# Phase-2 normalisation hand-off: PE filler and narrow-product order, and the ACT/DVE split of the transposed tiles

A Trainium2 kernel in raw Bass, reviewed for correctness before it was run.

## The reference

~~~python
import math
import jax, jax.numpy as jnp
from jax import lax
import numpy as np
D_MODEL = 1024
BATCH = 1
SEQ = 512
DEPTH = 2
CHUNK = 64
N_MIXERS = 2
HEAD_DIM_GDN = 128
N_HEADS_GDN = D_MODEL // HEAD_DIM_GDN
GDN_DIM = N_HEADS_GDN * HEAD_DIM_GDN
CONV_K = 4
HEAD_DIM_FOX = 64
N_HEADS_FOX = D_MODEL // HEAD_DIM_FOX
FOX_DIM = N_HEADS_FOX * HEAD_DIM_FOX
Q_BLOCK = 128
N_GROUPS = 4
EXPERTS_PER_GROUP = 8
TOP_K = 2
D_EXPERT = D_MODEL // 4
EPS = 1e-6
kernel_name = 'hybrid_gdn_fox_hmoe_adaln'
def rms_norm(x, gain=None):
    x32 = x.astype(jnp.float32)
    y = x32 * lax.rsqrt(jnp.mean(x32 * x32, axis=-1, keepdims=True) + EPS)
    if gain is not None:
        y = y * gain.astype(jnp.float32)
    return y.astype(x.dtype)
def l2_norm(x):
    x32 = x.astype(jnp.float32)
    return x32 * lax.rsqrt(jnp.sum(x32 * x32, axis=-1, keepdims=True) + EPS)
def causal_depthwise_conv(x, w):
    C = x.shape[-1]
    return lax.conv_general_dilated(
        x, w[:, None, :].astype(x.dtype), window_strides=(1,), padding=[(CONV_K - 1, 0)],
        dimension_numbers=('NWC', 'WIO', 'NWC'), feature_group_count=C)
def gated_delta_rule(q, k, v, log_alpha, beta):
    f32 = jnp.float32
    B, H, L, Dk = q.shape
    Dv = v.shape[-1]
    n = L // CHUNK
    q = (q.astype(f32) * Dk ** -0.5).reshape(B, H, n, CHUNK, Dk)
    k = k.astype(f32).reshape(B, H, n, CHUNK, Dk)
    v = v.astype(f32).reshape(B, H, n, CHUNK, Dv)
    beta = beta.astype(f32).reshape(B, H, n, CHUNK, 1)
    g = jnp.cumsum(log_alpha.astype(f32).reshape(B, H, n, CHUNK), axis=-1)
    diff = g[..., :, None] - g[..., None, :]
    incl = jnp.tril(jnp.ones((CHUNK, CHUNK), dtype=bool))
    strict = jnp.tril(jnp.ones((CHUNK, CHUNK), dtype=bool), -1)
    decay_incl = jnp.exp(jnp.where(incl, diff, -jnp.inf))
    decay_strict = jnp.where(strict, decay_incl, 0.0)
    kb = k * beta
    a_mat = jnp.einsum('bhnik,bhnjk->bhnij', kb, k) * decay_strict + jnp.eye(CHUNK, dtype=f32)
    u = lax.linalg.triangular_solve(a_mat, v * beta, left_side=True, lower=True)
    w = lax.linalg.triangular_solve(a_mat, kb * jnp.exp(g)[..., None], left_side=True, lower=True)
    qk = jnp.einsum('bhnik,bhnjk->bhnij', q, k) * decay_incl
    qg = q * jnp.exp(g)[..., None]
    g_last = g[..., -1]
    kd = k * jnp.exp(g_last[..., None] - g)[..., None]
    def step(S, xs):
        u_c, w_c, qg_c, qk_c, kd_c, gl_c = xs
        v_new = u_c - jnp.einsum('bhck,bhkv->bhcv', w_c, S)
        o_c = jnp.einsum('bhck,bhkv->bhcv', qg_c, S) + jnp.einsum('bhcs,bhsv->bhcv', qk_c, v_new)
        S = S * jnp.exp(gl_c)[..., None, None] + jnp.einsum('bhck,bhcv->bhkv', kd_c, v_new)
        return S, o_c
    xs = (jnp.moveaxis(u, 2, 0), jnp.moveaxis(w, 2, 0), jnp.moveaxis(qg, 2, 0),
          jnp.moveaxis(qk, 2, 0), jnp.moveaxis(kd, 2, 0), jnp.moveaxis(g_last, 2, 0))
    S0 = jnp.zeros((B, H, Dk, Dv), f32)
    _, o = lax.scan(step, S0, xs)
    return jnp.moveaxis(o, 0, 2).reshape(B, H, L, Dv)
def gdn_mixer(h, w_in, conv_w, a_log, dt_bias, o_gain, w_out):
    B, L, _ = h.shape
    proj = h @ w_in
    qkv, gate, a, b = jnp.split(proj, [3 * GDN_DIM, 4 * GDN_DIM, 4 * GDN_DIM + N_HEADS_GDN], axis=-1)
    qkv = jax.nn.silu(causal_depthwise_conv(qkv, conv_w))
    q, k, v = jnp.split(qkv, 3, axis=-1)
    to_heads = lambda t: t.reshape(B, L, N_HEADS_GDN, HEAD_DIM_GDN).transpose(0, 2, 1, 3)
    q = l2_norm(to_heads(q))
    k = l2_norm(to_heads(k))
    v = to_heads(v)
    beta = jax.nn.sigmoid(b.astype(jnp.float32)).transpose(0, 2, 1)
    log_alpha = (-jnp.exp(a_log.astype(jnp.float32))
                 * jax.nn.softplus(a.astype(jnp.float32) + dt_bias.astype(jnp.float32))).transpose(0, 2, 1)
    o = gated_delta_rule(q, k, v, log_alpha, beta).astype(h.dtype)
    o = o.transpose(0, 2, 1, 3)
    o = rms_norm(o, o_gain) * jax.nn.silu(gate.reshape(B, L, N_HEADS_GDN, HEAD_DIM_GDN))
    return o.reshape(B, L, GDN_DIM) @ w_out
def fox_mixer(h, w_in, b_f, q_gain, k_gain, w_out):
    B, L, _ = h.shape
    proj = h @ w_in
    q, k, v, g_out, f_logit = jnp.split(proj, [FOX_DIM, 2 * FOX_DIM, 3 * FOX_DIM, 4 * FOX_DIM], axis=-1)
    to_heads = lambda t: t.reshape(B, L, N_HEADS_FOX, HEAD_DIM_FOX)
    q = rms_norm(to_heads(q), q_gain).transpose(0, 2, 1, 3)
    k = rms_norm(to_heads(k), k_gain).transpose(0, 2, 1, 3)
    v = to_heads(v).transpose(0, 2, 1, 3)
    log_f = jax.nn.log_sigmoid(f_logit.astype(jnp.float32) + b_f.astype(jnp.float32))
    cum = jnp.cumsum(log_f, axis=1).transpose(0, 2, 1)
    scale = HEAD_DIM_FOX ** -0.5
    outs = []
    for blk in range(L // Q_BLOCK):
        q0 = blk * Q_BLOCK
        q1 = q0 + Q_BLOCK
        s = jnp.einsum('bhqd,bhkd->bhqk', q[:, :, q0:q1], k[:, :, :q1]).astype(jnp.float32) * scale
        s = s + cum[:, :, q0:q1, None] - cum[:, :, None, :q1]
        mask = jnp.arange(q1)[None, :] <= jnp.arange(q0, q1)[:, None]
        p = jax.nn.softmax(jnp.where(mask, s, -jnp.inf), axis=-1).astype(v.dtype)
        outs.append(jnp.einsum('bhqk,bhkd->bhqd', p, v[:, :, :q1]))
    o = jnp.concatenate(outs, axis=2).transpose(0, 2, 1, 3).reshape(B, L, FOX_DIM)
    o = o * jax.nn.sigmoid(g_out)
    return o @ w_out
def hier_moe(h, w_group, b_group, w_router, b_router, w_gate_up, w_down):
    B, L, D = h.shape
    t = h.reshape(-1, D)
    T = t.shape[0]
    f32 = jnp.float32
    g_prob = jax.nn.softmax((t @ w_group + b_group).astype(f32), axis=-1)
    g_p, g_idx = lax.top_k(g_prob, 1)
    e_logits = (t @ w_router + b_router).astype(f32).reshape(T, N_GROUPS, EXPERTS_PER_GROUP)
    e_sel = jnp.take_along_axis(e_logits, g_idx[:, :, None], axis=1)[:, 0]
    e_top, e_idx = lax.top_k(e_sel, TOP_K)
    e_w = jax.nn.softmax(e_top, axis=-1) * g_p
    e_comb = jnp.einsum('tk,tke->te', e_w, jax.nn.one_hot(e_idx, EXPERTS_PER_GROUP, dtype=f32))
    combine = (jax.nn.one_hot(g_idx[:, 0], N_GROUPS, dtype=f32)[:, :, None]
               * e_comb[:, None, :]).astype(h.dtype)
    y = jnp.zeros_like(t)
    for gi in range(N_GROUPS):
        hu = jnp.einsum('td,edf->tef', t, w_gate_up[gi])
        gate, up = jnp.split(hu, 2, axis=-1)
        act = jax.nn.silu(gate) * up * combine[:, gi, :, None]
        y = y + jnp.einsum('tef,efd->td', act, w_down[gi])
    return y.reshape(B, L, D)
def setup_inputs(seed: int = 0) -> dict:
    key = jax.random.key(seed)
    ks = jax.random.split(key, 24)
    nrm = lambda k, shape, s: jax.random.normal(k, shape, jnp.float32) * s
    n_a = (DEPTH + 1) // N_MIXERS
    n_b = DEPTH // N_MIXERS
    gdn_in = 4 * GDN_DIM + 2 * N_HEADS_GDN
    fox_in = 4 * FOX_DIM + N_HEADS_FOX
    dt = jnp.exp(jax.random.uniform(ks[7], (n_a, N_HEADS_GDN), jnp.float32,
                                    minval=math.log(1e-3), maxval=math.log(1e-1)))
    return {
        'x': nrm(ks[0], (BATCH, SEQ, D_MODEL), 1.0),
        'c': nrm(ks[1], (BATCH, D_MODEL), 1.0),
        'ada_w': nrm(ks[2], (DEPTH, D_MODEL, 6 * D_MODEL), 0.5 * D_MODEL ** -0.5),
        'ada_b': nrm(ks[3], (DEPTH, 6 * D_MODEL), 0.02),
        'gdn_w_in': nrm(ks[4], (n_a, D_MODEL, gdn_in), D_MODEL ** -0.5),
        'gdn_conv': nrm(ks[5], (n_a, CONV_K, 3 * GDN_DIM), CONV_K ** -0.5),
        'gdn_a_log': jnp.log(jax.random.uniform(ks[6], (n_a, N_HEADS_GDN), jnp.float32, minval=1.0, maxval=16.0)),
        'gdn_dt_bias': dt + jnp.log(-jnp.expm1(-dt)),
        'gdn_norm': 1.0 + nrm(ks[8], (n_a, HEAD_DIM_GDN), 0.02),
        'gdn_w_out': nrm(ks[9], (n_a, GDN_DIM, D_MODEL), GDN_DIM ** -0.5),
        'fox_w_in': nrm(ks[10], (n_b, D_MODEL, fox_in), D_MODEL ** -0.5),
        'fox_b_f': 3.0 + nrm(ks[11], (n_b, N_HEADS_FOX), 0.5),
        'fox_q_norm': 1.0 + nrm(ks[12], (n_b, HEAD_DIM_FOX), 0.02),
        'fox_k_norm': 1.0 + nrm(ks[13], (n_b, HEAD_DIM_FOX), 0.02),
        'fox_w_out': nrm(ks[14], (n_b, FOX_DIM, D_MODEL), FOX_DIM ** -0.5),
        'moe_w_group': nrm(ks[15], (DEPTH, D_MODEL, N_GROUPS), D_MODEL ** -0.5),
        'moe_b_group': nrm(ks[16], (DEPTH, N_GROUPS), 0.01),
        'moe_w_router': nrm(ks[17], (DEPTH, D_MODEL, N_GROUPS * EXPERTS_PER_GROUP), D_MODEL ** -0.5),
        'moe_b_router': nrm(ks[18], (DEPTH, N_GROUPS * EXPERTS_PER_GROUP), 0.01),
        'moe_w_gate_up': nrm(ks[19], (DEPTH, N_GROUPS, EXPERTS_PER_GROUP, D_MODEL, 2 * D_EXPERT), D_MODEL ** -0.5),
        'moe_w_down': nrm(ks[20], (DEPTH, N_GROUPS, EXPERTS_PER_GROUP, D_EXPERT, D_MODEL), D_EXPERT ** -0.5),
        'final_norm': 1.0 + nrm(ks[21], (D_MODEL,), 0.02),
    }
def reference(x, c, ada_w, ada_b, gdn_w_in, gdn_conv, gdn_a_log, gdn_dt_bias, gdn_norm, gdn_w_out,
              fox_w_in, fox_b_f, fox_q_norm, fox_k_norm, fox_w_out,
              moe_w_group, moe_b_group, moe_w_router, moe_b_router, moe_w_gate_up, moe_w_down,
              final_norm):
    c_act = jax.nn.silu(c)
    for i in range(DEPTH):
        ada = (c_act @ ada_w[i] + ada_b[i])[:, None, :]
        sh1, sc1, g1, sh2, sc2, g2 = jnp.split(ada, 6, axis=-1)
        h = rms_norm(x) * (1.0 + sc1) + sh1
        j = i // N_MIXERS
        if i % N_MIXERS == 0:
            y = gdn_mixer(h, gdn_w_in[j], gdn_conv[j], gdn_a_log[j], gdn_dt_bias[j], gdn_norm[j], gdn_w_out[j])
        else:
            y = fox_mixer(h, fox_w_in[j], fox_b_f[j], fox_q_norm[j], fox_k_norm[j], fox_w_out[j])
        x = x + g1 * y
        h = rms_norm(x) * (1.0 + sc2) + sh2
        x = x + g2 * hier_moe(h, moe_w_group[i], moe_b_group[i], moe_w_router[i], moe_b_router[i],
                              moe_w_gate_up[i], moe_w_down[i])
    return rms_norm(x, final_norm)
_drawn_inputs = setup_inputs
def setup_inputs(seed=0):
    import zlib
    import numpy as np
    out = dict(_drawn_inputs(seed))
    spreads = {}
    factors = {'gdn_norm': 6.449,
     'fox_b_f': 21.624,
     'fox_q_norm': 33.433,
     'fox_k_norm': 30.823,
     'moe_b_group': 30.096,
     'moe_b_router': 26.563,
     'final_norm': 7.515}
    for name, (base, spread) in spreads.items():
        noise = np.random.default_rng([zlib.crc32(name.encode()), seed]).standard_normal(out[name].shape)
        drawn = base * np.exp(spread * noise) if base else spread * noise
        out[name] = __import__('jax').numpy.asarray(drawn.astype(out[name].dtype))
    for name, factor in factors.items():
        out[name] = (out[name] * factor).astype(out[name].dtype)
    return out
~~~

## The kernel before

This version passed the check below.

Parts that the change does not touch are left out, as marked.

~~~python
from contextlib import ExitStack
import numpy as np
import concourse.bass as bass
from concourse import mybir
F32 = mybir.dt.float32
F32R = mybir.dt.float32r
I32 = mybir.dt.int32
ALU = mybir.AluOpType
ACT = mybir.ActivationFunctionType
AX_X = mybir.AxisListType.X
P = 128
T, D = 512, 1024
NT, KD = T // P, D // P
H = 8
NG, EPG = 4, 8
NE = NG * EPG
DE = 256
CONV = 4
LEVELS = 7
EPS = 1e-6
ADA_W = 256
ADA_FIRST = 8
ADA_PER_HEAD = 8
ADA_HEADS = 5
PIECES = ((), (0, 1), (2,), (3,), (4, 5), (6,), (7,))
NEG = -1e30
WO = 3 * NT
MIX_W = 16 * H // 2 + 16
C = 64
NB = T // C
MORE = 18
PAIRS = 8
FIRST = 5
SLOTS = 5
BIG = (4, 3, 2, 2, 2, 2, 2)
GROUPS = (3, 1, 4, 0, 5, 2, 6)
# ... lines 37 to 56 left out
ITEMS, RANK_AT, BASE, CAP = expert_plan()
NI, NP = len(ITEMS), len(RANK_AT)
ENDS = [max(s for s in range(NI) if p in ITEMS[s]) for p in range(NP)]
NO_ROW = 8192
GDN, FOX = 0, 1
# ... lines 62 to 83 left out
def build(nc, x, rows, ada_w, ada_b, gdn_w, gdn_ab, gdn_a_log, gdn_dt_bias, gdn_w_out,
          fox_w, fox_f, fox_b_f, fox_w_out, moe_rout_w, moe_rout_b, moe_w_gate_up, moe_w_down, final_norm, out):
    ctx = ExitStack()
    with ctx:
        def sb(name, shape, dt=F32):
            return ctx.enter_context(nc.sbuf_tensor(name, shape, dt))
# ... lines 90 to 93 left out
        def sem(name):
            return ctx.enter_context(nc.semaphore(name))
        def sems(name, n):
            return [sem(f"{name}{i}") for i in range(n)]
        ada_rows = nc.dram_tensor("ada_rows", (12, 4, ADA_W), F32, kind="Internal").ap()
        ada_row = lambda i: ada_rows[i:i + 1].rearrange("a j c -> a (j c)")
        h_rows = [nc.dram_tensor(f"h_rows{i}", (T, D), F32, kind="Internal").ap() for i in range(2)]
        x_rows = nc.dram_tensor("x_rows", (T, D), F32, kind="Internal").ap()
        cum_rows = nc.dram_tensor("cum_rows", (2 * H, T), F32, kind="Internal").ap()
        y_rows = [nc.dram_tensor(f"y_rows{i}", (4 * T, D // 2), F32, kind="Internal").ap() for i in range(2)]
        x_at = sb_next()
        X = sb("X", [P, NT, D])
        hT_at = sb_next()
        hT = sb("hT", [P, KD, T])
        wr_at = sb_next()
        Wr = sb("Wr", [P, 4, KD, 512])
# ... lines 110 to 133 left out
        abW = sb("abW", [P, KD, 2 * H])
        fW = sb("fW", [P, KD, 2 * H])
        taps = sb("taps", [P, 3 * CONV])
        iota_i = sb("iota_i", [P, NE], I32)
# ... lines 138 to 142 left out
        ada_bias = sb("ada_bias", [P, 2, ADA_W])
        modc = sb("modc", [P, 2, KD])
        ss = sb("ss", [P, NT])
        rstd = sb("rstd", [P, NT])
# ... lines 147 to 150 left out
        AR = 33 * 512
# ... lines 152 to 168 left out
        OT = cv(KD, T)
# ... lines 170 to 190 left out
        S = cv(P)
# ... lines 192 to 257 left out
        gidx_i = cv(4, 1, dt=I32)
        hT_rows = hT[:].rearrange("p k t -> p (k t)")
        down_w = [Dr[:, 0, :], Dr[:, 1, :], hT_rows[:, 0:2048], hT_rows[:, 2048:4096], shift_scale[:].rearrange("p s d -> p (s d)")]
        up_rows = [arena[:, 0:KD * T] if u is None else Wr[:, u].rearrange("p k n -> p (k n)") for u in (3, 1, None, 0, 2)]
# ... lines 262 to 264 left out
        Y = [arena[:, a:a + NT * D].rearrange("p (n d) -> p n d", n=NT) for a in (0, 8 * D)]
        PS = [ctx.enter_context(nc.psum_tensor(f"PS{i}", [P, 512], F32)) for i in range(8)]
# ... lines 267 to 318 left out
        M = {n: sem(f"moe_{n}") for n in ("xt_ps", "xt", "gu_ps", "sg", "ac", "at_ps", "at", "dn_ps", "yo", "cp_g", "cp_s")}
# ... lines 320 to 331 left out
        def _(sp):
# ... lines 333 to 353 left out
            load(bfb[:], fox_b_f[0].partition_broadcast(P), small2_in)
            load(fW[:], fox_f, small2_in)
            load(routB[:], moe_rout_b.partition_broadcast(P), small2_in)
            load(routW[:], moe_rout_w, small2_in)
# ... lines 358 to 405 left out
            def sublayer_rows(layer):
# ... lines 407 to 420 left out
                if layer == 0:
                    for j in range(2):
                        load(modc[:, j, :], ada_row(6 + j)[0].rearrange("(k p) -> p k", p=P), modc_in, slow=True)
            def experts(i):
                m = M
                B = i * NI
# ... lines 427 to 538 left out
        def _(pe):
# ... lines 540 to 542 left out
            def tile(ap, n):
                return ap[:, n * P:n * P + P]
            def busy(products):
                for _ in range(products):
                    mm(PS[7][:], ident[:], negmask[:, 0:4, :].rearrange("p l j -> p (l j)"), start=True, stop=True)
            def norm_transposes(phase, n):
                pe.wait_ge(n_h, 4 * phase + n + 1)
                if n >= 2:
# ... lines 551 to 555 left out
            def hT_ready(phase, n):
                pe.wait_ge(n_ta, 4 * phase + n + 1)
                pe.wait_ge(n_tb, 4 * phase + n + 1)
            def narrow(phase, tiles, w, width):
                for n in tiles:
                    hT_ready(phase, n)
                    if phase % 2 and n == 0:
                        pe.wait_ge(r_pos, 4 * (phase // 2) + 1)
                    for k in range(KD):
                        last = mm(PS[6][:, n * width:(n + 1) * width], tile(hT[:, k, :], n), w[:, k, :],
                                  start=(k == 0), stop=(k == KD - 1))
                return last
# ... lines 568 to 578 left out
            for a in range(ADA_FIRST):
# ... lines 580 to 582 left out
                if a in (1, 3):
                    norm_transposes(0, a - 1)
                    norm_transposes(0, a)
            pe.wait_ge(first_rows_ok, 2)
            for i in range(2):
# ... lines 588 to 591 left out
            for k in range(KD):
                pe.wait_ge(h_mod, k + 1)
                for n in range(NT):
                    last = mm(PS[6][:, n * 2 * H:(n + 1) * 2 * H], tile(hT[:, k, :], n), abW[:, k, :],
                              start=(k == 0 and n == 0), stop=(k == KD - 1 and n == NT - 1))
                last.then_inc(ab_ps, 1)
# ... lines 598 to 748 left out
            def out_projection(layer, w_sem, ready, ready_n):
# ... lines 750 to 756 left out
                for nh in range(2):
                    pe.wait_ge(w_sem[nh], (layer + 1) * MIX_W)
                    for n in range(NT):
# ... lines 760 to 767 left out
                        if u == NT + 2:
                            narrow(2 * layer + 1, [0], routW[:, layer], NG + NE)
                narrow(2 * layer + 1, [1], routW[:, layer], NG + NE)
                rows_turned(layer, NT - 1)
                narrow(2 * layer + 1, [2, 3], routW[:, layer], NG + NE).then_inc(r_ps, 1)
            def rows_turned(layer, n):
                phase = 2 * layer + 1
# ... lines 775 to 780 left out
            def experts(i):
                m = M
                B = i * NI
# ... lines 784 to 821 left out
                        for g in range(2):
                            for b in range(2):
                                at = C * k + 32 * b
                                last = mm(out_bank[C * g + 32 * b:C * g + 32 * b + 32, :], act_t[:, at:at + 32],
                                          ws[b][:, k * D + g * 512:k * D + g * 512 + 512], start=(k == 0), stop=(k == 1))
                    return last
                def loaded(sem_of, p, start):
                    per = len(range(p % SLOTS, NP, SLOTS))
                    pe.wait_ge(sem_of, start + 16 * (i * per + p // SLOTS + 1))
                def turn(e):
                    pe.wait_ge(m["xg"][e % 4], 16 * (e // 4 + 1) + 4 * B)
                    turn_rows(xg[e % 4], 2 + e % 2).then_inc(m["xt_ps"], 1)
                def gate_up(e):
                    u = e % 2
                    pe.wait_ge(m["xt"], B + e + 1)
                    for p in ITEMS[e]:
                        loaded(moe_w[p % SLOTS], p, moe_w_from[p % SLOTS])
                    ws = [up_w[p % SLOTS] for p in ITEMS[e]]
                    if len(ws) == 1:
                        gate_up_parts(PS[u], xgT[u], ws[0]).then_inc(m["gu_ps"], 1)
                    else:
                        gate_up_two(PS[u], xgT[u], ws).then_inc(m["gu_ps"], 1)
                def turn_act(e):
                    pe.wait_ge(m["ac"], B + e + 1)
                    tr(tile(PS[4], 0), ac[e % 2], ident[:]).then_inc(m["at_ps"], 1)
                def down(e):
                    u = e % 2
                    pe.wait_ge(m["at"], B + e + 1)
                    for p in ITEMS[e]:
                        loaded(moe_d[p % SLOTS], p, moe_d_from[p % SLOTS])
                    if e > 1:
                        pe.wait_ge(m["yo"], B + e - 1)
                    ws = [down_w[p % SLOTS] for p in ITEMS[e]]
                    if len(ws) == 1:
                        down_parts(PS[6 + u], acT[u], ws[0]).then_inc(m["dn_ps"], 1)
                    else:
                        down_two(PS[6 + u], acT[u], ws).then_inc(m["dn_ps"], 1)
                turn(0)
                gate_up(0)
                turn(1)
                for e in range(1, NI):
                    gate_up(e)
                    if e == 2:
                        slot_products(2, FIRST, NI, oh_item)
                    if e == 7:
                        slot_products(3, NI, NI + MORE, oh_item)
                    turn_act(e - 1)
                    if e < NI - 1:
                        turn(e + 1)
                    down(e - 1)
                turn_act(NI - 1)
                down(NI - 1)
                pe.wait_ge(idx_ok, 4 * i + 4)
                n_p = pe.value_load(nextra[0:1, 0:1], min_val=0, max_val=PAIRS)
                pairs[i] = n_p
                pe.wait_ge(m["yo"], B + NI)
                if i == 0:
                    pe.sem_inc(more_pe, 8)
                with pe.If(n_p > 0):
                    with pe.Fori(0, n_p) as j:
                        jj = so_far(pairs, i, j)
                        for u in range(2):
                            pe.wait_ge(more_xg[i][u], j * 16 + 16)
                            turn_rows(xg[u], 2 + u).then_inc(more_pe, 1)
                        for u in range(2):
                            pe.wait_ge(more_dve, jj * 6 + (u + 1))
                            pe.wait_ge(more_up[u], jj * 16 + 16)
                            gate_up_parts(PS[u], xgT[u], more_rows[u].rearrange("p (k n) -> p k n", k=KD)).then_inc(more_pe, 1)
                        for u in range(2):
                            pe.wait_ge(more_dve, jj * 6 + (u + 3))
                            tr(tile(PS[4], 0), ac[u], ident[:]).then_inc(more_pe, 1)
                            pe.wait_ge(more_act, jj * 4 + (7 + u))
                            pe.wait_ge(more_down[u], jj * 16 + 16)
                            down_parts(PS[6 + u], acT[u], Dr[:, u, :]).then_inc(more_pe, 1)
                with pe.Else():
                    pe.nop()
                pe.nop()
            out_projection(0, mix_w, ot_ok, H)
            experts(0)
            pe.wait_ge(y_in[0], 32 * 2)
            busy(3)
            for n in range(NT):
                norm_transposes(2, n)
                if n < NT - 1:
                    busy(1)
                    narrow(2, [n], fW, 2 * H)
            def gate_sums():
                pe.wait_ge(decay_dve, 6)
                w16 = 2 * H
                for n in range(NT):
                    for a in range(n + 1):
                        last = mm(tile(PS[5], n)[0:w16, :], lf[:, a * w16:(a + 1) * w16], (upto if a == n else ones)[:],
                                  start=(a == 0), stop=(a == n))
                last.then_inc(decay_ps, 1)
            def project_pair(p, slot, a, b):
                for f in range(a, b):
                    m, k = f // KD, f % KD
                    if m == 0:
                        pe.wait_ge(w_lo_pool, p * KD + (2 * KD + k + 1))
                    if m == 0 and isinstance(p, int) and p == 0:
                        pe.wait_ge(h_lo, KD + k + 1)
                    if k == 0:
                        after(pe, fev, p * 4 + (m - 1))
                    last = mm3(PS[m % 2][:], Whi[:, slot * KD + k, m * P:m * P + P], Wlo[:, slot * KD + k, m * P:m * P + P],
                               hHi[:, k, :], hLo[:, k, :], k)
                    if k == KD - 1:
                        last.then_inc(fpj_ps, 1)
            def attend(p, fill):
                pe.wait_ge(fev, p * 4 + 2)
                mm(PS[7][:], halves[:], sqr[0], start=True, stop=True).then_inc(fs_ps, 1)
                mm(PS[5][:], halves[:], sqr[1], start=True, stop=True).then_inc(fs_ps, 1)
                fill(0, 2)
                pe.wait_ge(fev, p * 4 + 3)
                for n in range(NT):
                    last = tr(tile(PS[4], n), tile(vT, n), ident[:])
                last.then_inc(vt_ps, 1)
                fill(2, 7)
                def scores(qt):
                    w = (qt + 1) * P
                    if qt == 0:
                        pe.wait_ge(qkh_ok, p * 2 + 2)
                    else:
                        pe.wait_ge(sc_ok, p * 8 + 2 * qt)
                    for a in range(2):
                        mm(PS[2 + a][:, 0:w], tile(qh, qt)[64 * a:64 * a + 64, :], kh[64 * a:64 * a + 64, 0:w],
                           start=True, stop=True).then_inc(sc_ps, 1)
                scores(0)
                for qt in range(NT):
                    fill(*((7, 10), (12, 16), (18, 21), (24, 28))[qt])
                    for a in range(2):
                        u = 2 * qt + a
                        pe.wait_ge(pn_ok, p * 8 + (u + 1))
                        if u == 0:
                            pe.wait_ge(vs_ok, p + 1)
                        if u == 1:
                            pe.wait_ge(fr_ok, p * 2 + 2)
                        if qt > 0:
                            pe.wait_ge(pt_ok, p * 8 + (u - 1))
                        for n in range(qt + 1):
                            last = tr(tile(PS[4 + a], n), tile(pS[a], n), ident[:])
                        last.then_inc(pt_ps, 1)
                    if qt < NT - 1:
                        scores(qt + 1)
                    fill(*((10, 12), (16, 18), (21, 24), (28, 32))[qt])
                    if qt == 0:
                        after(pe, on_ok, p)
                    pe.wait_ge(pt_ok, p * 8 + (2 * qt + 2))
                    for n in range(qt + 1):
                        for a in range(2):
                            last = mm(tile(PS[6], qt)[64 * a:64 * a + 64, :], vS[:, n, 64 * a:64 * a + 64], tile(pT[a], n),
                                      start=(n == 0), stop=(n == qt))
                    last.then_inc(pv_ps, 1)
            hT_ready(2, NT - 1)
            for k in range(KD + 2):
                if k < KD:
                    mm(PS[6][:, (NT - 1) * 2 * H:NT * 2 * H], tile(hT[:, k, :], NT - 1), fW[:, k, :],
                       start=(k == 0), stop=(k == KD - 1)).then_inc(ab_ps, 1)
                if k >= 2:
                    project_pair(0, 0, k - 2, k - 1)
            project_pair(0, 0, KD, 2 * KD)
            gate_sums()
            project_pair(0, 0, 2 * KD, 4 * KD)
            pe.wait_ge(decay_dve, 7)
            def pair_step(s, slot):
                attend(s - 1, lambda a, b: project_pair(s, slot, a, b))
            pair_step(1, 1)
            with pe.Fori(0, 3) as j:
                pair_step(j * 2 + 2, 0)
                pair_step(j * 2 + 3, 1)
            attend(H - 1, out_part(1, mix_w, on_ok, 4 * KD))
            out_projection(1, mix_w, on_ok, H)
            experts(1)
        @block.scalar
        def _(act):
            pairs = [0, 0]
            A = nc.scalar.activation
            link = Link(act, act_link)
            eps_ap, one_ap = eps_c[:, 0:1], eps_c[:, 1:2]
            def cp(dst, src):
                return nc.scalar.copy(dst, src)
            def log_exp_tables():
                nc.scalar.preload_act_table_set("natural_log_exp_and_others")
            def rsqrt(dst, src, scale, bias, tmp=None):
                tmp = dst if tmp is None else tmp
                link(A(tmp, src, ACT.Ln, bias=eps_ap[0:dst.shape[0]], scale=scale))
                return A(dst, tmp, ACT.Exp, bias=bias, scale=-0.5)
            def weights_hi(slot, pieces):
                for k in pieces:
                    cp(Whi[:, slot * KD + k, :], Wr[:, slot, k, :]).then_inc(w_hi, 1)
            def h_parts(phase):
                act.wait_ge(n_h, 4 * phase + NT)
                if phase:
                    act.wait_ge(x_out, 16 * NT)
                act.wait_ge(n_tb, 4 * phase + NT)
                act.wait_ge(n_ta, 4 * phase + NT)
                for k in range(KD):
                    cp(hHi[:, k, :], hT[:, k, :]).then_inc(h_hi, 1)
            def rstd_tile(phase, n):
                link(A(sq_junk, X[:, n, :], ACT.Square, accum_out=ss[:, n:n + 1]))
                rsqrt(rstd[:, n:n + 1], ss[:, n:n + 1], 1.0 / D, 0.0, ss[:, n:n + 1]).then_inc(n_rs, 1)
            def norm(phase):
                for n in range(NT):
                    act.wait_ge(wo_ok, (phase - 1) // 2 * WO + (NT if phase % 2 else 2 * NT) + n + 1)
                    if phase % 2 and n == NT - 1:
                        take_tile(phase, n - 1)
                    rstd_tile(phase, n)
                    if phase == 2:
                        act.wait_ge(n_rs, 4 * phase + n + 1)
                        nc.scalar.mul(hrow[n % 2], X[:, n, :], rstd[:, n:n + 1]).then_inc(n_h, 1)
                    if 0 < n and phase < 4 and not (phase % 2 and n == NT - 1):
                        take_tile(phase, n - 1)
                if phase < 4:
                    take_tile(phase, NT - 1)
            def take_tile(phase, n):
                act.wait_ge(n_tr, 4 * phase + n + 1)
                if phase == 2:
                    for k in range(4):
                        ins = A(hT[:, k, n * P:n * P + P], PS[2 + 2 * (n % 2)][:, k * P:k * P + P], ACT.Identity,
                                bias=modc[:, 0, k:k + 1], scale=modc[:, 1, k:k + 1])
                    ins.then_inc(n_ta, 1)
                    return
                cp(hT[:, 0:4, n * P:n * P + P], PS[2 + 2 * (n % 2)][:].rearrange("p (k j) -> p k j", k=4)).then_inc(n_ta, 1)
            nc.scalar.preload_act_table(ACT.Silu)
            act.wait_ge(consts, 4)
            act.wait_ge(small_in, 16 * 4)
            act.wait_ge(cols_ok, 2)
            A(cact[:], cols[:, 96:104], ACT.Silu).then_inc(act_setup, 1)
            log_exp_tables()
            act.wait_ge(x_in, 16)
            for n in range(NT):
                rstd_tile(0, n)
                if n > 0:
                    take_tile(0, n - 1)
            take_tile(0, NT - 1)
            act.wait_ge(mix_w[0], 16)
            weights_hi(0, range(KD))
            act.wait_ge(n_h, NT)
            for k in range(KD):
                act.wait_ge(h_mod, k + 1)
                cp(hHi[:, k, :], hT[:, k, :]).then_inc(h_hi, 1)
            act.wait_ge(small2_in, 16 * 6)
            link(A(nega[:], nega[:], ACT.Exp))
            nc.scalar.mul(nega[:], nega[:], -1.0).then_inc(act_setup, 1)
            act.wait_ge(decay_dve, 1)
            link(A(t_ab2, t_ab2, ACT.Exp))
            link(A(t_ab2, t_ab2, ACT.Ln, bias=one_ap))
            A(beta, beta, ACT.Exp, scale=-1.0).then_inc(decay_act, 1)
            act.wait_ge(decay_dve, 3)
            link(A(nbeg, gc, ACT.Exp))
            link(A(kdecay, kdecay, ACT.Exp))
            A(egl, egl, ACT.Exp).then_inc(decay_act, 1)
            def take_product(s, m):
                act.wait_ge(proj_ps, s * 4 + (m + 1))
                if m == 2:
                    act.wait_ge(conv_ok, s * 3 + 1)
                else:
                    after(act, conv_ok, s * 3 + (-1 if m == 1 else 0))
                cp(cin[m % 2][:, CONV - 1:], PS[m % 2][:]).then_inc(ev_pj, 1)
            def delta(d, s, take, par, w_n=None):
                act.wait_ge(k_ps, d + 1)
                for n in range(NT):
                    ins = A(aT[:, n * P:n * P + P], PS[3][:, n * P:n * P + P], ACT.Square, accum_out=ssk[:, n:n + 1])
                link(ins)
                link(A(lnk, ssk, ACT.Ln, bias=eps_ap))
                A(rk, lnk, ACT.Exp, scale=-0.5)
                A(irk, lnk, ACT.Exp, scale=0.5).then_inc(rk_ok, 1)
                act.wait_ge(diff_ok, d + 1)
                A(dT, dT, ACT.Exp).then_inc(dT_ok, 1)
                A(egB, PS[2][:], ACT.Exp).then_inc(egb_ok, 1)
                if not isinstance(d, int) or d > 0:
                    head_norm(d - 1)
                A(sqq, qkv[0], ACT.Square, scale=0.128)
                take_gate(d, par)
                take(0)
                act.wait_ge(x1_ps, d + 1)
                cp(Xi, PS[6][:]).then_inc(x1_ok, 1)
                for l in range(1, LEVELS):
                    act.wait_ge(p_ps, d * 6 + l)
                    cp(Pp, PS[4][:]).then_inc(p_ok, 1)
                    if l == 4:
                        take(1)
                    if w_n is not None:
                        if l == 1:
                            act.wait_ge(mix_w[par], w_n * 16)
                        weights_hi(par, PIECES[l])
                    if l == 4:
                        ada_item(d, 0)
                act.wait_ge(wt_ps, d + 1)
                cp(nWT, PS[4][:]).then_inc(wt_ok, 1)
                take(2)
                ada_item(d, 1)
                for n in range(NT):
                    act.wait_ge(vn_ps, d * 4 + (n + 1))
                    nc.scalar.mul(vnew[:, n % 2, :], PS[5][:, 0:P], rb[:, n:n + 1]).then_inc(vn_ok, 1)
                    silus(s, gate_s[par], n)
                act.wait_ge(o_ps, d + 1)
                A(osq, PS[7][:], ACT.Square).then_inc(osq_ok, 1)
# ... lines 1119 to 1161 left out
            def experts(i):
                m = M
                B = i * NI
# ... lines 1165 to 1238 left out
                act.wait_ge(vt_ps, p + 1)
                after(act, pv_ps, p * 4)
                cp(vS.rearrange("p n c -> p (n c)"), PS[4][:]).then_inc(vs_ok, 1)
                if w_n is not None:
                    act.wait_ge(mix_w[par], MIX_W + w_n * 16)
                for qt in range(NT):
                    w = (qt + 1) * P
                    for a in range(2):
                        u = 2 * qt + a
                        act.wait_ge(sc_ok, p * 8 + (u + 1))
                        after(act, pt_ps, p * 8 + (u - 1))
                        A(pS[a][:, 0:w], sS[a][:, 0:w], ACT.Exp, bias=nmx[:, u:u + 1],
                          accum_out=rsum[:, u:u + 1]).then_inc(pr_ok, 1)
                    if qt == 0:
                        take(0)
                    if w_n is not None:
                        weights_hi(par, (2 * qt,))
                    for a in range(2):
                        u = 2 * qt + a
                        act.wait_ge(pt_ps, p * 8 + (u + 1))
                        if a == 0:
                            after(act, pv_ps, p * 4 + qt)
                        cp(pT[a][:, 0:w], PS[4 + a][:, 0:w]).then_inc(pt_ok, 1)
                    if qt > 0:
                        take(qt)
                    if w_n is not None:
                        weights_hi(par, (2 * qt + 1,))
            for m in range(4):
                take_pair(0, m)
                if m == 1:
                    act.wait_ge(mix_w[1], MIX_W + 16)
                    weights_hi(1, range(KD))
            def pair_step(s, slot, w_n=None):
                attend(s - 1, lambda m: take_pair(s, m), 1 - slot, w_n)
            pair_step(1, 1, 2)
            with act.Fori(0, 2) as j:
                link.enter(j, 4)
                pair_step(j * 2 + 2, 0, j + 2)
                pair_step(j * 2 + 3, 1, j + 3)
                link.leave(2)
            pair_step(6, 0, 4)
            pair_step(7, 1)
            attend(7, lambda m: None, 1)
            experts(1)
            norm(4)
        @block.vector
        def _(dve):
            pairs = [0, 0]
            TT, TS, STT = nc.vector.tensor_tensor, nc.vector.tensor_scalar, nc.vector.scalar_tensor_tensor
            link = Link(dve, dve_link)
            cpv = nc.vector.tensor_copy
            dve.wait_ge(cols_ps, 1)
            cpv(cols[:], PS[0][:, 0:P]).then_inc(cols_ok, 1)
            dve.wait_ge(consts, 4)
            xi = hT[:, 0, 0:P].bitcast(I32)
            xj = hT[:, 0, P:2 * P].bitcast(I32)
            xl = hT[:, 1, 0:P].bitcast(I32)
            xf = hT[:, 2, 0:P]
            link(TT(xi, xi, xj, ALU.bitwise_xor))
            TS(negtri[:], upto[:], -1.0, -NEG, ALU.add, ALU.mult)
            for l in range(LEVELS):
                link(TS(xl, xi, l, None, ALU.logical_shift_right))
                link(TS(xf, xl, 1.0, -1.0, ALU.is_equal, ALU.mult))
                link(TT(negmask[:, l, :], xf, before[:], ALU.mult))
            dve.wait_ge(cols_ok, 2)
            def scale_one(phase):
                dve.wait_ge(bc_in, 32 * ((phase + 1) // 2))
                link(TS(scaleB, scaleB, 1.0, None, ALU.add))
            def h_tile(phase, n):
                dve.wait_ge(n_rs, 4 * phase + n + 1)
                if n >= 2:
                    if phase % 2:
                        dve.wait_ge(hr_out[n % 2], 16 * (2 * (phase // 2) + n // 2))
                    else:
                        dve.wait_ge(n_tr, 4 * phase + n - 1)
                link(STT(out=hrow[n % 2], in0=X[:, n, :], scalar=rstd[:, n:n + 1], in1=scaleB, op0=ALU.mult, op1=ALU.mult))
                TT(hrow[n % 2], hrow[n % 2], shiftB, ALU.add).then_inc(n_h, 1)
            def take_tile(phase, n):
                dve.wait_ge(n_tr, 4 * phase + n + 1)
                if phase == 2:
                    for k in range(4):
                        ins = TS(hT[:, 4 + k, n * P:n * P + P], PS[3 + 2 * (n % 2)][:, k * P:k * P + P],
                                 modc[:, 1, 4 + k:5 + k], modc[:, 0, 4 + k:5 + k], ALU.mult, ALU.add)
                    ins.then_inc(n_tb, 1)
                    return
                cpv(hT[:, 4:8, n * P:n * P + P], PS[3 + 2 * (n % 2)][:].rearrange("p (k j) -> p k j", k=4)).then_inc(n_tb, 1)
            for n in range(NT):
                dve.wait_ge(n_rs, n + 1)
                if n >= 2:
                    dve.wait_ge(n_tr, n - 1)
                TS(hrow[n % 2], X[:, n, :], rstd[:, n:n + 1], None, ALU.mult).then_inc(n_h, 1)
                if n > 0:
                    take_tile(0, n - 1)
            take_tile(0, NT - 1)
            for i in range(2):
                dve.wait_ge(ada_ps, 4 * (i + 1))
                TT(ada_acc[:, i, :], (PS[7], PS[0])[i][:, 0:ADA_W], ada_bias[:, i, :], ALU.add).then_inc(first_rows_ok, 1)
            dve.wait_ge(ada_ps, ADA_FIRST + 1)
            of_k = lambda ap: ap.rearrange("p (j kk) -> p kk j", kk=2)
            made = PS[1][:, 0:2 * KD].rearrange("p (i kk j) -> p i kk j", i=2, kk=2)
            cpv(of_k(modc[:, 0, :]), made[:, 0])
            link(TS(of_k(modc[:, 1, :]), made[:, 1], 1.0, None, ALU.add))
            dve.wait_ge(n_ta, NT)
            for k in range(KD):
                TS(hT[:, k, :], hT[:, k, :], modc[:, 1, k:k + 1], modc[:, 0, k:k + 1], ALU.mult, ALU.add).then_inc(h_mod, 1)
            def h_parts(phase):
                for k in range(KD):
                    dve.wait_ge(h_hi, phase // 2 * KD + k + 1)
                    dve.wait_ge(ab_ps, phase // 2 * KD + k + 1)
                    TT(hLo[:, k, :], hT[:, k, :], hHi[:, k, :], ALU.subtract).then_inc(h_lo, 1)
            hn = lambda ap: ap.rearrange("p (h n) -> p n h", h=H)
            h_parts(0)
            dve.wait_ge(ab_ps, KD)
            dve.wait_ge(small2_in, 16 * 6)
            ab = PS[6][:, 0:NT * 2 * H].rearrange("p (n c) -> p n c", n=NT)
            link(TT(hn(t_ab), ab[:, :, 0:H], dtb[:].unsqueeze(1).to_broadcast([P, NT, H]), ALU.add))
            link(TS(t_ab2, t_ab, -1.0, None, ALU.mult))
            TT(t_ab2, t_ab2, t_ab, ALU.min)
            cpv(hn(beta), ab[:, :, H:2 * H]).then_inc(decay_dve, 1)
            dve.wait_ge(decay_act, 1)
            link(STT(out=la, in0=t_ab, scalar=0.0, in1=t_ab2, op0=ALU.max, op1=ALU.add))
            dve.wait_ge(act_setup, 2)
            link(TT(hn(la), hn(la), nega[:].unsqueeze(1).to_broadcast([P, NT, H]), ALU.mult))
            link(TS(beta, beta, 1.0, None, ALU.add))
            nc.vector.reciprocal(beta, beta).then_inc(decay_dve, 1)
            dve.wait_ge(decay_ps, 1)
            link(cpv(gc, PS[5][:, 0:32]))
            link(cpv(egl, PS[5][:, 32:64]))
            TT(kdecay, egl, gc, ALU.subtract).then_inc(decay_dve, 1)
            dve.wait_ge(decay_act, 2)
            TS(nbeg, nbeg, -1.0, None, ALU.mult).then_inc(decay_dve, 1)
            dve.wait_ge(decay_dve, 4)
            def hcol(ap, d):
                return over(ap[:, ds(d * NT, NT)])
            def conv(s, m, taps_now=range(CONV)):
                src = cin[m % 2]
                for j in taps_now:
                    tap = taps[:, j * 3 + m:j * 3 + m + 1]
                    if j == 0:
                        dve.wait_ge(row_ok, s + 1)
                        dve.wait_ge(ev_pj, s * 4 + (m + 1))
                        link(TS(qkv[m], src[:, 0:T], tap, None, ALU.mult))
                    else:
                        ins = STT(out=qkv[m], in0=src[:, j:j + T], scalar=tap, in1=qkv[m], op0=ALU.mult, op1=ALU.add)
                        if j < CONV - 1:
                            link(ins)
                        else:
                            ins.then_inc(conv_ok, 1)
            def exponents(d):
                dve.wait_ge(gb_ps, d + 1)
                for n in range(NT):
                    cs = slice(n * P, n * P + P)
                    ins = STT(out=dT[:, cs], in0=PS[2][:, cs], scalar=gc[:, ds(d * NT + n, 1)], in1=negtri[:],
                              op0=ALU.subtract, op1=ALU.add)
                ins.then_inc(diff_ok, 1)
            def ada_item(d, i):
                dve.wait_ge(ada_part, d * ADA_PER_HEAD + 4 * (i + 1))
                after(dve, ada_out[i], d * 16)
                TT(ada_acc[:, i, :], (PS[2], PS[7])[i][:, 0:ADA_W], ada_bias[:, i, :], ALU.add).then_inc(ada_rowok, 1)
            def head_out(d, par):
                dve.wait_ge(ro_ok, d + 1)
                link(STT(out=rB, in0=PS[7][:], scalar=cols[:, 104:105], in1=rB, op0=ALU.mult, op1=ALU.mult))
                TT(OT[:, ds(d, 1), :].rearrange("p a t -> p (a t)"), rB, gate_s[par], ALU.mult).then_inc(ot_ok, 1)
# ... lines 1402 to 1649 left out
            def experts(i):
                m = M
                B = i * NI
# ... lines 1653 to 1728 left out
            def combine(i):
                phase = 2 * i + 2
                if phase < 4:
                    dve.wait_ge(modc_in, 32)
                    link(TS(modc[:, 1, :], modc[:, 1, :], 1.0, None, ALU.add))
                else:
                    dve.wait_ge(bc_in, 2 * 32 + 16)
# ... lines 1736 to 1800 left out
        def _(pool):
# ... lines 1802 to 1820 left out
            g.memset(eps_c[:, 3:4], float(np.log(64 ** -0.5)))
            g.iota(hT[:, 0, 0:P].bitcast(I32), pattern=[[1, P]], base=0, channel_multiplier=0)
            g.iota(hT[:, 0, P:2 * P].bitcast(I32), pattern=[[0, P]], base=0, channel_multiplier=1)
            g.iota(hT[:, 3, 0:2 * NT].bitcast(I32), pattern=[[2 * T, 2], [2 * P, NT]], base=1, channel_multiplier=2)
            g.iota(hT[:, 3, P:2 * P].bitcast(I32), pattern=[[0, 2], [1, C]], base=0, channel_multiplier=0)
            link(g.memset(half_m1[:], 0.0))
            g.memset(half_m1[0:C], -1.0)
            link(g.iota(iota_i[:], pattern=[[1, NE]], base=0, channel_multiplier=0))
            g.tensor_copy(iota_e[:], iota_i[:])
            g.tensor_copy(iota_r[:], hT[:, 3, P:2 * P].bitcast(I32))
            g.tensor_copy(dest1[:].rearrange("p k n -> p (k n)"), hT[:, 3, 0:2 * NT].bitcast(I32)).then_inc(consts, 1)
            pool.wait_ge(consts, 4)
            def weights_lo(slot, n, pieces=range(KD)):
# ... lines 1834 to 1866 left out
            def experts(i):
                m = M
                B = i * NI
# ... lines 1870 to 2025 left out
def kernel(**inputs):
# ... lines 2027 to 2032 left out
    for name, given in laid_out({k: _np.asarray(v) for k, v in inputs.items()}).items():
        a = _np.ascontiguousarray(given)
        arrays[f"in_{name}_dram"] = a
        args.append(nc.dram_tensor(f"in_{name}_dram", a.shape, _mybir.dt.from_np(a.dtype), kind="ExternalInput").ap())
    args.append(nc.dram_tensor("out_0_dram", (1, T, D), F32, kind="ExternalOutput").ap())
# ... lines 2038 to 2041 left out
~~~

## The change

The change tunes the stretch between the first expert layer and the FoX projections. The PE issues the transposes of tile n+1 before the gate product of tile n, and filler matmuls in the gaps keep the array busy. Evacuation of each transposed tile is rebalanced. ScalarE now applies scale and shift to three of the eight 128-column blocks and VectorE to five, so that the slower engine per block does less.

~~~diff
--- before.py
+++ after.py
@@ -898,14 +898,19 @@
                 pe.nop()
             out_projection(0, mix_w, ot_ok, H)
             experts(0)
             pe.wait_ge(y_in[0], 32 * 2)
-            busy(3)
-            for n in range(NT):
-                norm_transposes(2, n)
-                if n < NT - 1:
-                    busy(1)
-                    narrow(2, [n], fW, 2 * H)
+            busy(4)
+            norm_transposes(2, 0)
+            busy(2)
+            norm_transposes(2, 1)
+            narrow(2, [0], fW, 2 * H)
+            busy(2)
+            norm_transposes(2, 2)
+            narrow(2, [1], fW, 2 * H)
+            busy(1)
+            norm_transposes(2, 3)
+            narrow(2, [2], fW, 2 * H)
             def gate_sums():
                 pe.wait_ge(decay_dve, 6)
                 w16 = 2 * H
                 for n in range(NT):
@@ -1034,9 +1039,9 @@
                     take_tile(phase, NT - 1)
             def take_tile(phase, n):
                 act.wait_ge(n_tr, 4 * phase + n + 1)
                 if phase == 2:
-                    for k in range(4):
+                    for k in range(3):
                         ins = A(hT[:, k, n * P:n * P + P], PS[2 + 2 * (n % 2)][:, k * P:k * P + P], ACT.Identity,
                                 bias=modc[:, 0, k:k + 1], scale=modc[:, 1, k:k + 1])
                     ins.then_inc(n_ta, 1)
                     return
@@ -1315,11 +1320,11 @@
                 TT(hrow[n % 2], hrow[n % 2], shiftB, ALU.add).then_inc(n_h, 1)
             def take_tile(phase, n):
                 dve.wait_ge(n_tr, 4 * phase + n + 1)
                 if phase == 2:
-                    for k in range(4):
-                        ins = TS(hT[:, 4 + k, n * P:n * P + P], PS[3 + 2 * (n % 2)][:, k * P:k * P + P],
-                                 modc[:, 1, 4 + k:5 + k], modc[:, 0, 4 + k:5 + k], ALU.mult, ALU.add)
+                    for k in range(3, KD):
+                        ins = TS(hT[:, k, n * P:n * P + P], PS[2 + k // 4 + 2 * (n % 2)][:, (k % 4) * P:(k % 4) * P + P],
+                                 modc[:, 1, k:k + 1], modc[:, 0, k:k + 1], ALU.mult, ALU.add)
                     ins.then_inc(n_tb, 1)
                     return
                 cpv(hT[:, 4:8, n * P:n * P + P], PS[3 + 2 * (n % 2)][:].rearrange("p (k j) -> p k j", k=4)).then_inc(n_tb, 1)
             for n in range(NT):
~~~

## The check

The check is the build for the chip, then a run in the instruction-level simulator with its race detector on. The run must end, and the outputs must be finite and agree with the reference within bounds. The ways it can end:

A. it passes
B. a data race: two accesses to the same memory (SBUF, PSUM or DRAM) that nothing orders, a PSUM bank conflict among them
C. a semaphore race: a wait that different increments can meet, or an increment or clear that is not ordered with a wait and can change what the wait sees
D. deadlock or hang: instructions wait on each other for ever, whether the build finds the cycle, the simulator stops, or the run times out
E. NaN or inf turns up in an output or on the way
F. wrong values: finite, but they differ from the reference by more than the check allows
G. a read of memory that was never written or still holds another tile's data, or an access out of bounds
H. the build refuses the kernel: no space, an operand or instruction that the hardware rules do not allow, or a check of the builder such as low-precision accumulation
I. the chip stops the program with an error

## The review, before the run

**PSUM banks 2 to 5: evacuation in phase 2 (highest risk).** `norm_transposes(2, n)` fills two banks per tile: blocks 0..3 in `PS[2 + 2*(n%2)]` and blocks 4..7 in the next bank. Before, ACT read only the first bank and DVE only the second.

Now ACT reads k=0..2, columns 0..383 of `PS[2 + 2*(n%2)]`. DVE runs `for k in range(3, KD)` with `PS[2 + k // 4 + 2*(n%2)]`. For k=3 that is the same bank, columns 384..511, on all 128 partitions.

Both engines start from the same condition, `wait_ge(n_tr, 4 * phase + n + 1)`, and neither waits for the other. `n_ta` and `n_tb` are raised after the reads and are consumed by the PE and by later readers of `hT`.

Worked for n=3: ACT and DVE can both be released by `n_tr` = 12. ACT's first instruction reads PS[4] columns 0..127. DVE's first instruction, k=3, reads PS[4] columns 384..511. DVE puts the shared block first, so the overlap is the likely case. For n=0 the bank is PS[2].

The Trainium skill, "PSUM — Partial Sum Buffer", says that two engines on one bank and quadrant at once collide. This covers ScalarE and VectorE reads at disjoint columns, and ordering has to be by bank, not by address. No line of the change closes this.

Elsewhere the visible code orders two readers of one bank. `A(egB, PS[2][:], ACT.Exp)` follows `act.wait_ge(diff_ok, d + 1)`, and DVE reads PS[7] in `head_out` only after `ro_ok`. Those orders also follow from data, so they do not show whether the detector counts read against read.

**Indices.** k=3 maps to bank offset 0, columns 384..511; k=4..7 map to bank offset 1, columns 0..511. `modc[:, 1, k:k + 1]` and `modc[:, 0, k:k + 1]` match. Each `hT` block is written exactly once, so values are right if the reads are.

**Transposes running ahead.** T1 no longer follows `hT_ready(2, 0)`. It writes PS[4] and PS[5] while tile 0 is read from PS[2] and PS[3]. It waits for `n_h` ≥ 10, raised by ACT after DVE's `wo_ok`, and both come after the expert work. T2 reuses PS[2] and PS[3]. Its guard under `if n >= 2` is not shown, but phase 0 runs the same function with no narrow product between and needs both takes there.

**hrow reuse.** ACT writes `hrow[0]` for n=2 after `take_tile(2, 0)` has seen `n_tr` ≥ 9, and `hrow[1]` for n=3 after `n_tr` ≥ 10. Safe.

**Semaphore counts.** `n_ta` and `n_tb` still rise once per tile, on the last instruction of each take. `n_tr` rises once per transpose group. The narrow products of tiles 0..2 raise nothing, so moving them later withholds no signal.

**Deadlock.** The PE order is T0, T1, narrow 0, T2, narrow 1, T3, narrow 2. ACT's order is mul0, mul1, take0, mul2, take1, mul3, take2, take3. Every wait is met by earlier work. Tile 3's narrow product still runs after `hT_ready(2, NT - 1)`.

**PS[6] and PS[7].** The narrow groups in PS[6] run one after another, each closed before the next `start`. Filler writes PS[7], which has no reader here, and `busy` already ran at this point.

**hT writes.** Block 3 was expert down-weight storage. DVE writes it after `n_tr`, which follows the PE's expert matmuls. Later, `hT_ready` and ACT's `h_parts` wait for both engines, and DVE's `hLo` waits for `h_hi`. Safe.

**Numerics.** The fp32 formula is the same; one block changes engine.

The least trusted place is the k=3 read by DVE in ACT's bank. The remaining doubt is whether the check reports two unordered reads of one bank.

A 37%, B 55%, C 1%, D 2%, E 0.5%, F 1.5%, G 1%, H 1%, I 1%.

Forecast: B.

## The result

The version failed with a data race.

~~~text
PsumBankConflict: PSUM bank conflict (core 0): Activation READ(PS2) and the earlier DVE READ(PS2) both use PSUM bank 2, partitions 0-31, and nothing orders them: the earlier instruction is DVE instruction #825 and engine Activation is only synchronized with DVE instructions through #824. Two engines may not access one 2048-byte PSUM bank within the same 32-partition quadrant at the same time, reads included and whether or not their bytes overlap (here partitions 0-127 on DVE and 0-127 on Activation): the bank is one single-ported RAM per partition and the hardware does not arbitrate. On trn2 the NEFF runs to completion and NRT reports TRAINIUM_NC_ERROR_TYPE_PSUM_COLLISION (NRT_EXEC_COMPLETED_WITH_ERR, code 1004), a colliding read can return corrupted data and a colliding Activation or DVE write is mostly dropped; measured for every pairing of a PE write, an Activation read or write and a DVE read or write in one block, clean across quadrants and across banks. Order the two with a semaphore wait, or put them on different banks. (neuron-cc's scheduler fences such pairs, in a pass concourse does not run; Tile serializes the accesses to each PSUM bank.)
Prior Instruction I-12190 : DVE TensorScalarPtr wait:S[n_tr]>=9 out=[dt.float32@hT_set+1536:[[4096, 128], [1, 128]]] in=[dt.float32@PS2_set+384:[[512, 128], [1, 128]], dt.float32@modc_set+11:[[16, 128], [1, 1]], dt.float32@modc_set+3:[[16, 128], [1, 1]]] op0=AluOpType.mult reverse0=False op1=AluOpType.add reverse1=False apply_transpose=False is_tensor_scalar_addr=False is_scalar_tensor_tensor=False is_tensor_tensor_scan=False negate_second_output=False 
Current Instruction I-9681 : ACT Activation wait:S[n_tr]>=9 out=[dt.float32@hT_set:[[4096, 128], [1, 128]]] in=[dt.float32@PS2_set:[[512, 128], [1, 128]], dt.float32@modc_set:[[16, 128], [1, 1]], dt.float32@modc_set+8:[[16, 128], [1, 1]], 0] func=ActivationFunctionType.Identity 
~~~

## The repair

A later version passed the same check. Against the failing version:

~~~diff
--- before.py
+++ after.py
@@ -1034,19 +1034,19 @@
                         act.wait_ge(n_rs, 4 * phase + n + 1)
                         nc.scalar.mul(hrow[n % 2], X[:, n, :], rstd[:, n:n + 1]).then_inc(n_h, 1)
                     if 0 < n and phase < 4 and not (phase % 2 and n == NT - 1):
                         take_tile(phase, n - 1)
                 if phase < 4:
                     take_tile(phase, NT - 1)
             def take_tile(phase, n):
                 act.wait_ge(n_tr, 4 * phase + n + 1)
                 if phase == 2:
-                    for k in range(3):
+                    for k in range(4):
                         ins = A(hT[:, k, n * P:n * P + P], PS[2 + 2 * (n % 2)][:, k * P:k * P + P], ACT.Identity,
                                 bias=modc[:, 0, k:k + 1], scale=modc[:, 1, k:k + 1])
                     ins.then_inc(n_ta, 1)
                     return
                 cp(hT[:, 0:4, n * P:n * P + P], PS[2 + 2 * (n % 2)][:].rearrange("p (k j) -> p k j", k=4)).then_inc(n_ta, 1)
             nc.scalar.preload_act_table(ACT.Silu)
             act.wait_ge(consts, 4)
             act.wait_ge(small_in, 16 * 4)
             act.wait_ge(cols_ok, 2)
@@ -1315,21 +1315,21 @@
                     if phase % 2:
                         dve.wait_ge(hr_out[n % 2], 16 * (2 * (phase // 2) + n // 2))
                     else:
                         dve.wait_ge(n_tr, 4 * phase + n - 1)
                 link(STT(out=hrow[n % 2], in0=X[:, n, :], scalar=rstd[:, n:n + 1], in1=scaleB, op0=ALU.mult, op1=ALU.mult))
                 TT(hrow[n % 2], hrow[n % 2], shiftB, ALU.add).then_inc(n_h, 1)
             def take_tile(phase, n):
                 dve.wait_ge(n_tr, 4 * phase + n + 1)
                 if phase == 2:
-                    for k in range(3, KD):
-                        ins = TS(hT[:, k, n * P:n * P + P], PS[2 + k // 4 + 2 * (n % 2)][:, (k % 4) * P:(k % 4) * P + P],
-                                 modc[:, 1, k:k + 1], modc[:, 0, k:k + 1], ALU.mult, ALU.add)
+                    for k in range(4):
+                        ins = TS(hT[:, 4 + k, n * P:n * P + P], PS[3 + 2 * (n % 2)][:, k * P:k * P + P],
+                                 modc[:, 1, 4 + k:5 + k], modc[:, 0, 4 + k:5 + k], ALU.mult, ALU.add)
                     ins.then_inc(n_tb, 1)
                     return
                 cpv(hT[:, 4:8, n * P:n * P + P], PS[3 + 2 * (n % 2)][:].rearrange("p (k j) -> p k j", k=4)).then_inc(n_tb, 1)
             for n in range(NT):
                 dve.wait_ge(n_rs, n + 1)
                 if n >= 2:
                     dve.wait_ge(n_tr, n - 1)
                 TS(hrow[n % 2], X[:, n, :], rstd[:, n:n + 1], None, ALU.mult).then_inc(n_h, 1)
                 if n > 0:
~~~

## Which parts matter

Each of these was run through the same check:

- only the part of the repair at lines 1043 to 1043 (from `for k in range(3):`) of the failing version: failed with a data race, as before
- only the part of the repair at lines 1324 to 1326 (from `for k in range(3, KD):`) of the failing version: gave wrong values ("output 0 (1, 512, 1024): relative error 1.195e-01 (under 2e-2 is asked for); farthest at (0, 140, 857): 0.4384159743785858 for -10.522754669189453")

## Why

The fault is in the two phase-2 branches of `take_tile`.

ScalarE's branch runs `for k in range(3):` and reads `PS[2 + 2 * (n % 2)][:, k * P:k * P + P]`. VectorE's branch runs `for k in range(3, KD):` and reads `PS[2 + k // 4 + 2 * (n % 2)]`. For k=3 the term `k // 4` is 0, so VectorE reads columns 384..511 of the bank from which ScalarE reads columns 0..383. For k=4..7 the term is 1 and VectorE stays in its own bank.

Both engines start from the same line, `wait_ge(n_tr, 4 * phase + n + 1)`. That wait orders each of them after the PE's transposes, but not after each other. `n_ta` and `n_tb` are raised at the end of the two takes, and neither branch waits for the other's.

The tool's operands fix the trip. `S[n_tr]>=9` is 4·2+0+1, so phase 2 and n=0, and the bank is PS[2]. `hT_set+1536` is 3·512, block k=3. `modc_set+11` and `modc_set+3` are `modc[:, 1, 3]` and `modc[:, 0, 3]`, with KD = 8. So the prior instruction is VectorE's k=3, the first of its loop. The current one writes `hT_set` at offset 0, reads PS2 at offset 0 and takes modc columns 0 and 8, so it is ScalarE's k=0.

VectorE's read is its instruction #825, while ScalarE "is only synchronized with DVE instructions through #824". Both reads cover partitions 0-127, so they share every quadrant. That the columns are disjoint does not help, as the message says.

The repair puts both loops back to four blocks each: ScalarE takes 0..3 from the even bank, VectorE takes 4..7 from `PS[3 + 2 * (n % 2)]`. The runs of the parts separate the two halves:

- **ScalarE part alone:** the race stays, because VectorE still reads k=3 from ScalarE's bank.
- **VectorE part alone:** the race no longer stops the run, and it ends with wrong values, relative error 1.195e-01. ScalarE then writes blocks 0..2 and VectorE 4..7, so nothing writes block 3 of `hT` in phase 2. By the code, `hT_rows[:, 0:2048]` is an expert down-weight slot that covers that block. The later products would therefore read leftover data there; what those bytes held is not shown.

So the VectorE lines remove the conflict, and the ScalarE line gives block 3 a writer again. Both are needed. This is a cure and does not merely silence the check: each bank again has one reading engine per tile.

The new PE order, with `busy(4)`, `busy(2)` and the delayed `narrow` calls, is not in the repair's diff. It remains in the passing version and has no part in the fault.

The evidence does not settle some points:

- The run stopped at n=0. The same lines put both engines on one bank for n=1..3 as well; where VectorE's takes stand in `combine` is left out, and a conflict there is not run.
- A 3/5 split in which VectorE does k=3 last, after waiting for `n_ta` to reach `4 * phase + n + 1`, would order the two reads of the bank. It is not run, and whether it would save time is not shown.

## On a chip

Yes, if the two reads overlap in time. One semaphore value releases both and the shared block is VectorE's first, but when each engine reaches its take is not shown. The Trainium skill's page "PSUM — Partial Sum Buffer" reports a measured ScalarE-read and VectorE-read pair on one bank and quadrant raising the collision error, even at disjoint columns, and says that colliding readers mostly get wrong data. This kernel itself was not run on a chip.

## The review in hindsight

The review was right in both cause and letter. The deciding step was to evaluate the new bank index for the one block that moved: "For k=3 that is the same bank, columns 384..511, on all 128 partitions." It then noted that both engines start from the same wait on `n_tr` and that neither waits for the other. It named PS[2] for n=0, the bank in the message.

It kept 37% on a pass because it could not tell whether the detector counts two reads as a conflict. It looked for another pair of readers in the visible code and found only pairs that data dependencies already order, so that doubt was fairly stated.

One small weakness is the remark "DVE puts the shared block first, so the overlap is the likely case." Likelihood in time matters on the chip. The tool's message rests on the missing order alone, so the race would be there whichever position k=3 had in the loop, unless a wait were added.

## What to carry to other kernels

When work on a PSUM result is rebalanced between two engines, compute the bank index of every block that moves. A split that does not fall on a bank boundary puts two engines on one bank, and disjoint columns or read-only access do not make that safe. A shared wait on the producer orders neither consumer against the other, so keep one engine per bank and quadrant, or make one engine wait for a signal that covers the other's last access to the bank, and check that the bank's next writer is ordered after both. When reverting such a split, change both loops, since one alone leaves a block with two readers or with no writer.
